# A change to a kernel

A Trainium2 kernel in Tile. Each change is traced through the code before it is run; then its result is given, and at the end why.

## The inputs

From the reference program:

~~~python
D_MODEL = 1024
BATCH = 1
SEQ = 512
DEPTH = 1
HEAD_DIM = 64
FOX_HEADS = 8
MOBA_HEADS = 8
FOX_WIDTH = FOX_HEADS * HEAD_DIM
MOBA_WIDTH = MOBA_HEADS * HEAD_DIM
ROPE_DIM = HEAD_DIM // 4
ROPE_THETA = 500000.0
FOX_Q_BLOCK = 128
FOX_FORGET_BIAS = 2.0
MOBA_BLOCK = 256
MOBA_TOPK = 3
MOBA_Q_CHUNK = 32
RMS_EPS = 1e-6
IN_SPLITS = (FOX_WIDTH, FOX_WIDTH, FOX_WIDTH, FOX_WIDTH,
             MOBA_WIDTH, MOBA_WIDTH, MOBA_WIDTH, MOBA_WIDTH,
             D_MODEL, D_MODEL, FOX_HEADS)
IN_WIDTH = 4 * FOX_WIDTH + 4 * MOBA_WIDTH + 2 * D_MODEL + FOX_HEADS
kernel_name = "fox_moba_gated_hybrid"
_drawn_inputs = setup_inputs
def setup_inputs(seed: int = 0) -> dict:
    key = jax.random.key(seed)
    ks = jax.random.split(key, 12)
    f32 = jnp.float32
    x = jax.random.normal(ks[0], (BATCH, SEQ, D_MODEL), f32)
    norm_g = 1.0 + 0.02 * jax.random.normal(ks[1], (DEPTH, D_MODEL), f32)
    w_in = jax.random.normal(ks[2], (DEPTH, D_MODEL, IN_WIDTH), f32) * D_MODEL ** -0.5
    b_f = FOX_FORGET_BIAS + 0.1 * jax.random.normal(ks[3], (DEPTH, FOX_HEADS), f32)
    b_gate = 0.02 * jax.random.normal(ks[4], (DEPTH, 2, D_MODEL), f32)
    fox_q_g = 1.0 + 0.02 * jax.random.normal(ks[5], (DEPTH, HEAD_DIM), f32)
    fox_k_g = 1.0 + 0.02 * jax.random.normal(ks[6], (DEPTH, HEAD_DIM), f32)
    moba_q_g = 1.0 + 0.02 * jax.random.normal(ks[7], (DEPTH, HEAD_DIM), f32)
    moba_k_g = 1.0 + 0.02 * jax.random.normal(ks[8], (DEPTH, HEAD_DIM), f32)
    w_fox = jax.random.normal(ks[9], (DEPTH, FOX_WIDTH, D_MODEL), f32) * FOX_WIDTH ** -0.5
    w_moba = jax.random.normal(ks[10], (DEPTH, MOBA_WIDTH, D_MODEL), f32) * MOBA_WIDTH ** -0.5
    w_out = jax.random.normal(ks[11], (DEPTH, D_MODEL, D_MODEL), f32) * D_MODEL ** -0.5
    return {"x": x, "norm_g": norm_g, "w_in": w_in, "b_f": b_f, "b_gate": b_gate,
            "fox_q_g": fox_q_g, "fox_k_g": fox_k_g, "moba_q_g": moba_q_g,
            "moba_k_g": moba_k_g, "w_fox": w_fox, "w_moba": w_moba, "w_out": w_out}
def setup_inputs(seed=0):
    import zlib
    import numpy as np
    out = dict(_drawn_inputs(seed))
    spreads = {}
    factors = {'norm_g': 8.0,
     'b_f': 6.431,
     'b_gate': 8.0,
     'fox_q_g': 8.0,
     'fox_k_g': 8.0,
     'moba_q_g': 8.0,
     'moba_k_g': 8.0}
    for name, (base, spread) in spreads.items():
        noise = np.random.default_rng([zlib.crc32(name.encode()), seed]).standard_normal(out[name].shape)
        drawn = base * np.exp(spread * noise) if base else spread * noise
        out[name] = __import__('jax').numpy.asarray(drawn.astype(out[name].dtype))
    for name, factor in factors.items():
        out[name] = (out[name] * factor).astype(out[name].dtype)
    return out
~~~

## The kernel

This version passes the check below. Parts that the changes do not touch are left out, as marked.

~~~python
from contextlib import ExitStack
import concourse.bass as bass
import concourse.tile as tile
from concourse import mybir
from concourse._compat import with_exitstack
F32 = mybir.dt.float32
F32R = mybir.dt.float32r
AF = mybir.ActivationFunctionType
OP = mybir.AluOpType
AX = mybir.AxisListType
P = 128
S = 512
D = 1024
NT = S // P
KT = D // P
HD = 64
CW = 256
EPS = 1e-6
NEG = -3.0e38
WARM = 8
WR = 4
C_NG, C_BG, C_FQ, C_FK, C_MQ, C_MK, C_BF, C_GQ, C_GK, C_END = 0, 8, 24, 25, 26, 27, 28, 36, 52, 68
@with_exitstack
def fox_moba_kernel(ctx: ExitStack, tc, xT, x, w_in, w_fl, w_fox, w_moba, w_out, cst, rope, out):
    nc = tc.nc
    V, A, G, T = nc.vector, nc.scalar, nc.gpsimd, nc.tensor
    con = ctx.enter_context(tc.tile_pool(name="con", bufs=1))
    sb = ctx.enter_context(tc.tile_pool(name="sb", bufs=1))
    dr = ctx.enter_context(tc.tile_pool(name="dr", bufs=1, space=bass.MemoryType.DRAM))
    ps = ctx.enter_context(tc.tile_pool(name="ps", bufs=1, space=bass.MemoryType.PSUM))
    stage = {}
    def enter(name):
        if stage:
            stage.pop("guard").__exit__(None, None, None)
        stage["guard"] = tc.tile_pool(name=name, bufs=1, reuse_waits="tile")
        stage["pool"] = stage["guard"].__enter__()
    def t2(tag, bufs, name, shape=(P, 512), dt=F32):
        pool = stage["pool"] if tag in ("qs", "pt", "pc", "ys") else sb
        return pool.tile(list(shape), dt, name=name, tag=tag, bufs=bufs)
    def pst(tag, bufs, name):
        return ps.tile([P, 512], F32, name=name, tag=tag, bufs=bufs)
    def pj(name):
        return pst("pj", 2, name)
    def tp(name):
        return pst("tp", 3, name)
    XT, RAW = {}, {}
    def first_loads():
        def xt(eng, k):
            XT[k] = t2("y", 15, f"xt{k}")
            eng.dma_start(out=XT[k], in_=xT[:, k, :])
        def w(k0, k1):
            hf = k0 // 4
            if hf not in RAW:
                RAW[hf] = sb.tile([P, 4, CW], F32, name=f"wr_fqa{hf}", tag="wr", bufs=WR)
            nc.sync.dma_start(out=RAW[hf][:, k0 - 4 * hf:k1 - 4 * hf], in_=w_in[0, :, k0:k1, :])
# ... lines 56 to 66 left out
    cs = con.tile([P, C_END], F32, name="cs")
    rp = con.tile([P, NT, 32], F32, name="rp")
    wfl = con.tile([P, KT, 8], F32, name="wfl")
    def col(c, n=1):
        return cs[:, c:c + n]
    ident = con.tile([P, P], F32, name="ident")
    triU = con.tile([P, P], F32, name="triU")
    ones = con.tile([P, P], F32, name="ones")
    mask = con.tile([P, 512], F32, name="mask")
# ... lines 76 to 86 left out
    G.affine_select(ident, ones, pattern=[[1, P]], compare_op=OP.is_equal, fill=0.0,
                    base=0, channel_multiplier=-1)
    G.affine_select(triU, ones, pattern=[[1, P]], compare_op=OP.is_ge, fill=0.0,
                    base=0, channel_multiplier=-1)
# ... lines 91 to 93 left out
    Gh = con.tile([P, KT, S], F32R, name="Gh")
    Gl = con.tile([P, KT, S], F32R, name="Gl")
    Z = {}
    def split_x(*ks):
        for k in ks:
            xt = XT[k]
            zh, zl = Z[k] = [stage["pool"].tile([P, S], F32R, name=f"Z{hl}{k}") for hl in "hl"]
            A.activation(zh, xt, AF.Copy, scale=col(C_NG + k))
            V.scalar_tensor_tensor(zl, xt, col(C_NG + k), zh.bitcast(F32), op0=OP.mult, op1=OP.subtract)
    chunks = {}
    def split(src, n, name, half=False):
        hi = sb.tile([P, 4, 264], F32R, name=f"wh_{name}", tag="wh", bufs=4)
        lo = sb.tile([P, 4, 264], F32R, name=f"wl_{name}", tag="wl", bufs=4)
        A.activation(hi[:, :, 0:n], src, AF.Copy)
        for eng, q in ((V, slice(0, 2)), (G, slice(2, 4))) if half else ((V, slice(0, 4)),):
            eng.tensor_tensor(out=lo[:, q, 0:n], in0=src[:, q], in1=hi[:, q, 0:n].bitcast(F32), op=OP.subtract)
        return hi, lo
    def load_fl(name, c0, hf):
        raw = sb.tile([P, 4, CW], F32, name=f"wr_{name}{hf}", tag="qk", bufs=4)
        nc.sync.dma_start(out=raw, in_=w_in[c0 // CW, :, 4 * hf:4 * hf + 4, :])
        hi, lo = split(raw, CW, f"{name}{hf}")
        f = wfl[:, 4 * hf:4 * hf + 4, :]
        A.activation(hi[:, :, CW:264], f, AF.Copy)
        V.tensor_tensor(out=lo[:, :, CW:264], in0=f, in1=hi[:, :, CW:264].bitcast(F32), op=OP.subtract)
        chunks.setdefault(name, []).append((hi, lo))
    def first_split(hf, between):
        raw = RAW[hf]
        hi = sb.tile([P, 4, 264], F32R, name=f"wh_fqa{hf}", tag="wh", bufs=4)
        lo = sb.tile([P, 4, 264], F32R, name=f"wl_fqa{hf}", tag="wl", bufs=4)
# ... lines 123 to 131 left out
    COLS = {}
# ... lines 133 to 141 left out
    HALF = [False]
    loads, preps, first_prep = [], [], {}
    done = {"loads": 0, "preps": 0}
    def pump(i):
        while True:
            j = done["loads"]
            if j < len(loads) and (j < WR or loads[j - WR][1] < done["preps"]):
                loads[j][0]()
                done["loads"] += 1
            elif done["preps"] < len(preps) and done["preps"] <= i + 3:
                preps[done["preps"]]()
                done["preps"] += 1
            else:
                return
    def stream(name):
        first_prep[name] = len(preps)
        if name[0] == "G":
            group(name)
            return
        if name == "WO":
            group_o()
            return
        w, n, cnt = ((w_fox, int(name[2]), 1) if name[:2] == "wf" else (w_moba, int(name[2]), 1) if name[:2] == "wm"
                     else (w_in, COLS[name] // CW, 2))
        for hf in range(cnt):
            raw = {}
            def load(hf=hf, raw=raw):
                raw[0] = sb.tile([P, 4, CW], F32, name=f"wr_{name}{hf}", tag="wr", bufs=WR)
                nc.sync.dma_start(out=raw[0], in_=w[n, :, 4 * hf:4 * hf + 4, :])
            def prep(hf=hf, raw=raw):
                chunks.setdefault(name, []).append(split(raw[0], CW, f"{name}{hf}", HALF[0] and name[1] in "qkvz"))
            loads.append((load, len(preps)))
            preps.append(prep)
    ms2 = con.tile([P, NT, 2], F32, name="ms2")
    mm = con.tile([P, NT], F32, name="mm")
    r = con.tile([P, NT], F32, name="r")
    e2 = con.tile([P, NT], F32, name="e2")
    mh = con.tile([P, 8], F32, name="mh")
    def x_stats():
        G.memset(mh, -0.5)
        for t in range(NT):
            for hf in range(2):
                xt = t2("y", 15, f"x{t}{hf}")
                nc.sync.dma_start(out=xt, in_=x[t * P:(t + 1) * P, hf * 512:(hf + 1) * 512])
                j = t2("u", 4, "junk")
                A.activation(j, xt, AF.Square, accum_out=ms2[:, t, hf:hf + 1])
        V.tensor_add(mm, ms2[:, :, 0], ms2[:, :, 1])
        V.tensor_scalar(mm, mm, 1.0 / D, EPS, op0=OP.mult, op1=OP.add)
        V.tensor_scalar(e2, mm, EPS, None, op0=OP.mult)
        G.tensor_tensor(out=r, in0=mm, in1=mh[:, :NT], op=OP.pow)
    rbc = con.tile([P, S], F32, name="rbc")
    def norm_row():
        p = pst("lg", 2, "p_rbc")
        for t in range(NT):
            T.transpose(p[:, t * P:(t + 1) * P], r[:, t:t + 1].to_broadcast([P, P]), ident)
        A.activation(rbc, p, AF.Copy)
    def normalise(*ks):
        for k in ks:
            V.scalar_tensor_tensor(XT[k], XT[k], col(C_NG + k), rbc, op0=OP.mult, op1=OP.mult)
            A.activation(Gh[:, k, :], XT[k], AF.Copy)
            V.tensor_tensor(out=Gl[:, k, :], in0=XT[k], in1=Gh[:, k, :].bitcast(F32), op=OP.subtract)
    HT = S // 2
    S_dram = [dr.tile([4, P, 4, HT], F32, name=f"s_dram{hl}") for hl in "hl"]
    S_AT = {"S3": 0, "S2": 1, "S1": 2, "S4": 3}
    SB = []
    def make_sums(k):
        def tl(tag, dt=F32):
            return t2("y", 15, f"sum_{tag}", dt=dt)
# ... lines 210 to 213 left out
        V.tensor_tensor(out=s3, in0=a[:, 0:HT], in1=a[:, HT:S], op=OP.subtract)
        V.tensor_tensor(out=s1, in0=b[:, HT:S], in1=a[:, HT:S], op=OP.subtract)
# ... lines 216 to 223 left out
        def store():
            for d, t in out:
                A.dma_start(out=d, in_=t)
        return store
    def load_sums():
        for i in range(4):
            SB.append([stage["pool"].tile([P, 4, HT], F32R, name=f"S{i}{hl}") for hl in "hl"])
            for d, t in zip(S_dram, SB[i]):
                nc.gpsimd.dma_start(out=t.bitcast(F32), in_=d[i])
    def left(what, k):
        if what[0] == "S":
            return [x[:, k] for x in SB[S_AT[what]]]
        t, kk = int(what[1]) - 1, 4 * (int(what[2]) - 1) + k
        return [x[:, kk, t * HT:(t + 1) * HT] for x in (Gh, Gl)]
    QN, VT = {}, {}
    xf = con.tile([P, NT, 8], F32, name="xf")
    def mm3(o, pairs, lo_first=False):
        n = len(pairs)
        for i, (a, b) in enumerate(pairs):
            T.matmul(o, a, b, start=(i == 0), stop=(i == n - 1))
    def unit_mm(p, name, t, hfs=(0, 1), first=True, last=True):
        n = 264 if name == "fka" else CW
        for hf in hfs:
            hi, lo = chunks[name][hf]
            for k in range(4):
                kk = 4 * hf + k
                st = slice(t * P, (t + 1) * P)
                T.matmul(p[:, :n], Gh[:, kk, st], hi[:, k, :n], start=(kk == 0), stop=False)
                T.matmul(p[:, :n], Gh[:, kk, st], lo[:, k, :n], start=False, stop=False)
                T.matmul(p[:, :n], Gl[:, kk, st], hi[:, k, :n], start=False, stop=(kk == KT - 1))
    def evac_qk(p, name, t):
        if name not in QN:
            QN[name] = sb.tile([P, NT, CW], F32, name=f"qn_{name}", tag="qk", bufs=4)
        A.activation(QN[name][:, t, :], p[:, :CW], AF.Copy)
        if name == "fka":
            V.scalar_tensor_tensor(xf[:, t, :], p[:, CW:264], r[:, t:t + 1], col(C_BF, 8),
                                   op0=OP.mult, op1=OP.add)
        if t % 2:
            norm_qk(name, slice(t - 1, t + 1))
            if name[0] == "m":
                do_rope(name, slice(t - 1, t + 1))
    def norm_qk(name, ts):
        qn = QN[name][:, ts, :]
        sq = t2("u", 4, "sq", (P, 2, CW))
        ss = sb.tile([P, 2, 4], F32, name="ss", tag="ss", bufs=4)
        ff = sb.tile([P, 2, 4], F32, name="ff", tag="ff", bufs=4)
        A.activation(sq, qn, AF.Square)
        V.tensor_reduce(out=ss, in_=sq.rearrange("p t (h d) -> p t h d", d=HD), axis=AX.X, op=OP.add)
# ... lines 272 to 276 left out
        G.tensor_tensor(out=f2, in0=ss.rearrange("p t h -> p (t h)"), in1=mh, op=OP.pow)
        q3 = qn.rearrange("p t (h d) -> p (t h) d", d=HD)
        G.tensor_tensor(out=q3, in0=q3, in1=f2[:, :, None].to_broadcast([P, 8, HD]), op=OP.mult)
    def evac_v(p, name, t):
        if name not in VT:
            VT[name] = sb.tile([P, NT, 4, P], F32R, name=f"v_{name}", tag="v", bufs=2)
        v = VT[name]
        pv = p[:, :CW].rearrange("p (h d) -> p h d", d=HD)
        A.activation(v[:, t, :, 0:HD], pv, AF.Copy)
        V.tensor_tensor(out=v[:, t, :, HD:P], in0=pv, in1=v[:, t, :, 0:HD].bitcast(F32), op=OP.subtract)
    CA = {}
    def rope_tables():
        nc.sync.dma_start(out=rp, in_=rope)
        for nm, c in (("mq", C_GQ), ("mk", C_GK)):
            tab = con.tile([P, NT, 32], F32, name=f"tab_{nm}")
            g = col(c, 16)
            G.tensor_tensor(out=tab[:, :, 0:16], in0=rp[:, :, 0:16],
                            in1=g[:, None, :].to_broadcast([P, NT, 16]), op=OP.mult)
            G.tensor_tensor(out=tab[:, :, 16:24], in0=rp[:, :, 16:24],
                            in1=g[:, None, 8:16].to_broadcast([P, NT, 8]), op=OP.mult)
            G.tensor_tensor(out=tab[:, :, 24:32], in0=rp[:, :, 24:32],
                            in1=g[:, None, 0:8].to_broadcast([P, NT, 8]), op=OP.mult)
            CA[nm] = tab
    def do_rope(name, ts):
        qn = QN[name][:, ts, :].rearrange("p t (h d) -> p t h d", d=HD)
        tab = CA[name[:2]]
        ra = stage["pool"].tile([P, 2, 4, 16], F32, name="ra", tag="ra", bufs=2)
        rb = stage["pool"].tile([P, 2, 4, 16], F32, name="rb", tag="rb", bufs=1)
        G.tensor_tensor(out=ra, in0=qn[:, :, :, 0:16],
                        in1=tab[:, ts, None, 0:16].to_broadcast([P, 2, 4, 16]), op=OP.mult)
        G.tensor_tensor(out=rb[:, :, :, 0:8], in0=qn[:, :, :, 8:16],
                        in1=tab[:, ts, None, 16:24].to_broadcast([P, 2, 4, 8]), op=OP.mult)
        G.tensor_tensor(out=rb[:, :, :, 8:16], in0=qn[:, :, :, 0:8],
                        in1=tab[:, ts, None, 24:32].to_broadcast([P, 2, 4, 8]), op=OP.mult)
        G.tensor_tensor(out=qn[:, :, :, 0:16], in0=ra, in1=rb, op=OP.add)
    def first_qk(name, tags):
        banks = [pst(tg, n, f"{name}_{i}") for i, (tg, n) in enumerate(tags)]
        n = 264 if name == "fka" else CW
        for kk in range(KT):
            hi, lo = chunks[name][kk // 4]
            k = kk % 4
            for t in range(NT):
                st = slice(t * P, (t + 1) * P)
                T.matmul(banks[t][:, :n], Z[kk][0][:, st], hi[:, k, :n], start=(kk == 0), stop=False)
                T.matmul(banks[t][:, :n], Z[kk][0][:, st], lo[:, k, :n], start=False, stop=False)
                T.matmul(banks[t][:, :n], Z[kk][1][:, st], hi[:, k, :n], start=False, stop=(kk == KT - 1))
        return banks
    def unit(name, t):
        def go():
            p = pj(f"pj_{name}{t}")
            unit_mm(p, name, t)
            if name[1] == "v":
                evac_v(p, name, t)
            else:
                evac_qk(p, name, t)
        return go
    def tr_mm(p, name, c):
        cc = slice(c * P, (c + 1) * P)
        for hf in range(2):
            hi, lo = chunks[name][hf]
            for k in range(4):
                kk = 4 * hf + k
                gh, gl = Z[kk] if name[0] == "f" else (Gh[:, kk, :], Gl[:, kk, :])
                T.matmul(p, hi[:, k, cc], gh, start=(kk == 0), stop=False)
                T.matmul(p, hi[:, k, cc], gl, start=False, stop=False)
                T.matmul(p, lo[:, k, cc], gh, start=False, stop=(kk == KT - 1))
    ZS = {}
# ... lines 344 to 358 left out
    LR = con.tile([64, S], F32R, name="LR")
    KLt, Q2t = {}, {}
    def zero_kl():
        for o in range(2):
            Q2t[o] = stage["pool"].tile([P, S], F32R, name=f"Q2{o}")
        for b in range(2):
            for o in range(2):
                KLt.setdefault(o, []).append(stage["pool"].tile([P, S], F32R, name=f"KL{o}{b}"))
        for o in range(2):
            rows = slice(HD, P) if o == 0 else slice(0, HD)
            for tl in KLt[o] + [Q2t[o]]:
                G.memset(tl[rows, :].bitcast(F32), 0.0)
    FG = []
    def forget_exp():
        f2 = xf.rearrange("p t h -> p (t h)")
        FG.extend(stage["pool"].tile([P, NT * 8], F32, name=f"fg_{i}") for i in range(7))
        na, e = FG[:2]
        V.tensor_scalar(na, f2, -1.0, None, op0=OP.mult)
        V.tensor_tensor(out=na, in0=na, in1=f2, op=OP.min)
        A.activation(e, na, AF.Exp)
    def forget():
# ... lines 380 to 382 left out
        pre = stage["pool"].tile([P, NT, 8], F32, name="fg_pre")
        V.tensor_scalar(d, e, 2.0, None, op0=OP.add)
        V.reciprocal(d, d)
        V.tensor_tensor(out=s, in0=e, in1=d, op=OP.mult)
        V.tensor_tensor(out=s2, in0=s, in1=s, op=OP.mult)
# ... lines 388 to 390 left out
        V.scalar_tensor_tensor(acc, acc, 1.0, s, op0=OP.add, op1=OP.mult)
        V.tensor_scalar(lf, f2, 0.0, None, op0=OP.min)
# ... lines 393 to 400 left out
        c8 = stage["pool"].tile([P, NT, 8], F32, name="c8")
        ch = stage["pool"].tile([P, NT, 8], F32R, name="ch")
        cl = stage["pool"].tile([P, NT, 8], F32R, name="cl")
        V.tensor_scalar(c8, pc[:, :n].rearrange("p (t h) -> p t h", h=8), 8.0, None, op0=OP.mult)
        V.tensor_copy(ch, c8)
        V.tensor_tensor(out=cl, in0=c8, in1=ch.bitcast(F32), op=OP.subtract)
# ... lines 407 to 417 left out
    def moba_begin():
        for o in range(2):
            rows = slice(HD, HD + 32) if o == 0 else slice(0, 32)
            for tl in KLt[o]:
                G.memset(tl[rows, :].bitcast(F32), 0.0)
    Y = {}
    mkn = con.tile([P, 16, 4], F32, name="negm")
    rs = con.tile([P, 16, 4], F32, name="rsum")
    ri = con.tile([P, 16, 4], F32, name="rinv")
    R_dram = dr.tile([16, NT, P], F32, name="r_dram")
    def attn_group(br, half, gq, gk):
        fox = br == "f"
        qn, kn = QN[f"{br}q{half}"], QN[f"{br}k{half}"]
        hb = 4 * (half == "b") + (0 if fox else 8)
        last = br + half == "mb"
        st = {}
        def Tr(pr):
            def go():
                pq, pk = tp("p_qT"), tp("p_kT")
                for t in range(NT):
                    T.transpose(pq[:, t * P:(t + 1) * P], qn[:, t, pr * P:(pr + 1) * P], ident)
                for t in range(NT):
                    T.transpose(pk[:, t * P:(t + 1) * P], kn[:, t, pr * P:(pr + 1) * P], ident)
                for o in range(2):
                    h = 2 * pr + o
                    me, ot = (slice(0, HD), slice(HD, P)) if o == 0 else (slice(HD, P), slice(0, HD))
                    qs = t2("qs", 4, "QS", dt=F32R)
                    kh = t2("qs", 4, "KH", dt=F32R)
                    kl = KLt[o][pr]
                    A.activation(qs[me, :], pq[me, :], AF.Copy, scale=gq[me, :])
                    V.scalar_tensor_tensor(qs[ot, :], pq[me, :], gq[me, :], qs[me, :].bitcast(F32),
                                           op0=OP.mult, op1=OP.subtract)
                    A.activation(kh[me, :], pk[me, :], AF.Copy, scale=gk[me, :])
                    nc.scalar.dma_start(out=kh[ot, :].bitcast(F32), in_=kh[me, :].bitcast(F32))
                    V.scalar_tensor_tensor(kl[me, :], pk[me, :], gk[me, :], kh[me, :].bitcast(F32),
                                           op0=OP.mult, op1=OP.subtract)
                    q2 = qs
                    if fox:
                        q2 = Q2t[o]
                        lr = slice(HD, HD + 4) if o == 0 else slice(0, 4)
                        hh = hb + h
                        nc.sync.dma_start(out=q2[lr, :].bitcast(F32), in_=LR[hh:32:8, :].bitcast(F32))
                        nc.sync.dma_start(out=kl[lr, :].bitcast(F32), in_=LR[32 + hh:64:8, :].bitcast(F32))
                        nc.scalar.dma_start(out=q2[me, :].bitcast(F32), in_=qs[me, :].bitcast(F32))
                    st[h] = (qs, kh, kl, q2)
            return go
        def Aa(h):
            def go():
                qs, kh, kl, q2 = st[h]
                hh = hb + h
                pts = []
                for i in range(NT):
                    n = P * (i + 1)
                    lg = pst("lg", 2, "lg")
                    qt = slice(i * P, (i + 1) * P)
                    T.matmul(lg[:, :n], qs[:, qt], kh[:, :n], start=True, stop=False)
                    T.matmul(lg[:, :n], q2[:, qt], kl[:, :n], start=False, stop=True)
                    pt = stage["pool"].tile([P, n], F32, name=f"p{i}", tag=f"p{i}", bufs=2)
                    V.tensor_tensor_reduce(pt, lg[:, :n], mask[:, 512 - n:512], -0.125, 3.0e38,
                                           op0=OP.add, op1=OP.min, accum_out=mkn[:, hh, i:i + 1])
                    A.activation(pt, pt, AF.Exp, bias=mkn[:, hh, i:i + 1], scale=-1.0,
                                 accum_out=rs[:, hh, i:i + 1])
                    pts.append(pt)
                st[h] = pts
                if h % 2:
                    inverse_sums(h // 2)
                elif h:
                    sums_in(0)
            return go
        def inverse_sums(pr):
            h0 = hb + 2 * pr
            V.reciprocal(ri[:, h0:h0 + 2, :], rs[:, h0:h0 + 2, :])
        def sums_out(pr):
            h0 = hb + 2 * pr
            p = tp("p_ri")
            T.transpose(p[:8, :P], ri[:, h0:h0 + 2, :].rearrange("p h t -> p (h t)"), ident)
            rt = sb.tile([8, P], F32, name="rinv_t", tag="rinv_t", bufs=1)
            A.activation(rt, p[:8, :P], AF.Copy, scale=0.5)
            A.dma_start(out=R_dram[h0:h0 + 2].rearrange("h t p -> (h t) p"), in_=rt)
        def sums_in(pr):
            if last and pr:
                return
            rb = st["r", pr] = stage["pool"].tile([P, S], F32, name="rinv_bc", tag="rinv_bc", bufs=1)
            for o in range(2):
                A.dma_start(out=rb[o * HD:(o + 1) * HD, :],
                            in_=R_dram[hb + 2 * pr + o].rearrange("t p -> (t p)").partition_broadcast(HD))
        def Bb(h):
            def go():
                pts, vt = st[h], VT[f"{br}v{half}"]
                o = h % 2
                pv = pst("pv", 1, "pv")
                def blk(dst, i, j):
                    T.transpose(dst, pts[i][:, j * P:(j + 1) * P], ident)
                def spl(p, n):
                    tag, w, bufs = ("pt", 512, 4) if n == 512 else ("pc", 256, 2)
                    hi = t2(tag, bufs, "pth", (P, w), F32R)
                    lo = t2(tag, bufs, "ptl", (P, w), F32R)
                    A.activation(hi[:, :n], p[:, :n], AF.Copy)
                    V.tensor_tensor(out=lo[:, :n], in0=p[:, :n], in1=hi[:, :n].bitcast(F32), op=OP.subtract)
                    return hi, lo
                def pvm(j, hl, c0, n, start, stop):
                    T.matmul(pv[:, P * j:P * j + n], vt[:, j, h, :], hl[0][:, c0:c0 + n], start=start, stop=False)
                    T.matmul(pv[:, P * j:P * j + n], vt[:, j, h, :], hl[1][:, c0:c0 + n], start=False, stop=stop)
                pa = tp("p_a")
                for i in range(4):
                    blk(pa[:, i * P:(i + 1) * P], i, 0)
                pb = tp("p_b")
                for i in range(1, 4):
                    blk(pb[:, (i - 1) * P:i * P], i, 1)
                blk(pb[:, 384:512], 3, 3)
                ha = spl(pa, 512)
                hbb = spl(pb, 512)
                pc = tp("p_cc")
                for i in range(2, 4):
                    blk(pc[:, (i - 2) * P:(i - 1) * P], i, 2)
                hc = spl(pc, 256)
                pvm(0, ha, 0, 512, True, False)
                pvm(1, hbb, 0, 384, False, False)
                pvm(3, hbb, 384, 128, False, False)
                pvm(2, hc, 0, 256, False, True)
                pr = h // 2
                if o == 0:
                    st["y", pr] = t2("u", 4, "ypair") if last and pr else t2("ys", 1, "ypair")
                y = st["y", pr]
                me, ot = (slice(0, HD), slice(HD, P)) if o == 0 else (slice(HD, P), slice(0, HD))
                sh = t2("u", 4, "ysh")
                A.activation(sh[me, :], pv[ot, :], AF.Copy)
                V.tensor_tensor(out=y[me, :], in0=pv[me, :], in1=sh[me, :], op=OP.add)
                if o == 0 and not (last and pr):
                    sums_out(pr)
                elif pr:
                    sums_in(1)
            return go
        def Yp(pr):
            def go():
                y = st["y", pr]
                gp = 2 * (half == "b") + pr
                yh = t2("y", 15, f"yh{br}{gp}", dt=F32R)
                yl = t2("y", 15, f"yl{br}{gp}", dt=F32R)
                if last and pr:
                    zr, rb = ZS[br, gp], pst("lg", 2, "p_rinv")
                    h0 = hb + 2 * pr
                    rw = t2("u", 4, "rinv_w")
                    for o in range(2):
                        G.tensor_scalar(rw.rearrange("p (t o d) -> p t o d", o=2, d=HD)[:, :, o, :],
                                        ri[:, h0 + o, :, None].to_broadcast([P, NT, HD]), 0.5, None, op0=OP.mult)
                    for t in range(NT):
                        T.transpose(rb[:, t * P:(t + 1) * P], rw[:, t * P:(t + 1) * P], ident)
                    V.tensor_tensor(out=zr, in0=zr, in1=rb, op=OP.mult)
                else:
                    zr = st["r", pr]
                    G.tensor_tensor(out=zr, in0=ZS[br, gp], in1=zr, op=OP.mult)
                V.tensor_tensor(out=y, in0=y, in1=zr, op=OP.mult)
                A.activation(yh, y, AF.Copy)
                V.tensor_tensor(out=yl, in0=y, in1=yh.bitcast(F32), op=OP.subtract)
                Y[br, gp] = (yh, yl)
            return go
        return ([Tr(0)], [Aa(0), Aa(1), Tr(1), Bb(0), Aa(2), Bb(1), Yp(0), Aa(3)], [Bb(2), Bb(3)], [Yp(1)])
    FS, MG = {}, {}
    def br_mm(p, name, br, c):
        hi, lo = chunks[name][0]
        cc = slice(c * P, (c + 1) * P)
        for k in range(4):
            yh, yl = Y[br, k]
            T.matmul(p, hi[:, k, cc], yh, start=(k == 0), stop=False)
            T.matmul(p, hi[:, k, cc], yl, start=False, stop=False)
            T.matmul(p, lo[:, k, cc], yh, start=False, stop=(k == 3))
    def unit_f(i, c):
        def go():
            j = 2 * i + c
            p = pj(f"pf{j}")
            br_mm(p, f"wf{i}", "f", c)
            if j == 0:
                f = sb.tile([P, 4, S], F32, name="f03", tag="v", bufs=2)
                FS[0], FS[1] = f[:, 0:2, :], f[:, 2:4, :]
            elif j in (4, 6):
                FS[j // 2] = sb.tile([P, 2, S], F32, name=f"f{j}", tag="qk", bufs=4)
            A.activation(FS[i][:, c, :], p, AF.Copy)
        return go
    SG = {}
    PRODUCTS = (("A11", 1), ("S3", 3), ("A12", 2), ("S2", 1), ("S1", 1), ("A22", 3), ("S4", 1))
    groups = {}
    def group(name):
        ga, i = name[1] == "A", int(name[2])
        wa, wb = (f"g{'a' if ga else 'b'}{i}", f"g{'a' if ga else 'b'}{i + 2}")
        st = {}
        R, B = {}, {}
        base = len(preps)
        def plus(o, a, b):
            V.tensor_tensor(out=o, in0=a, in1=b, op=OP.add)
        def rows(nm, hf):
            return w_in[COLS[nm] // CW, :, 4 * hf:4 * hf + 4, :]
        def load(key, nm, hf):
            def go():
                R[key] = sb.tile([P, 4, CW], F32, name=f"wr_{nm}{hf}", tag="wr", bufs=WR)
                nc.sync.dma_start(out=R[key], in_=rows(nm, hf))
                if key == "12":
                    G.dma_start(out=R[key], in_=rows(wb, 1), accum_op=OP.add)
            return go
        def prep(n):
            def go():
                if n == 3:
                    plus(R["12"], R["22"], R["11"])
                elif n == 5:
                    plus(R["21"], R["21"], R["12"])
                key = ("11", "12", "21", "12", "11", "21", "22")[n]
                B[n] = split(R[key], CW, f"{name}{n}")
                if n == 0:
                    G.dma_start(out=R["11"], in_=rows(wb, 0), accum_op=OP.add)
            return go
        for key, nm, hf, last in (("11", wa, 0, 4), ("12", wb, 0, 5), ("22", wb, 1, 6), ("21", wa, 1, 5)):
            loads.append((load(key, nm, hf), base + last))
        preps.extend(prep(n) for n in range(7))
        def product(n):
            what, b = PRODUCTS[n]
            if n < 3:
                st[b] = pst(("pj", "tp", "tp")[b - 1], (2, 3, 3)[b - 1], f"pb{b}_{name}")
            p = st[b]
            hi, lo = B[n]
            for c in range(2):
                o = p[:, c * HT:(c + 1) * HT]
                cc = slice(c * P, (c + 1) * P)
                for k in range(4):
                    lh, ll = left(what, k)
                    T.matmul(o, hi[:, k, cc], lh, start=(n < 3 and c == 0 and k == 0), stop=False,
                             skip_group_check=True)
                    T.matmul(o, hi[:, k, cc], ll, start=False, stop=False, skip_group_check=True)
                    T.matmul(o, lo[:, k, cc], lh, start=False, stop=(k == 3), skip_group_check=True)
        def two(a):
            return a.rearrange("p (c t) -> p c t", t=HT)
        def keep(n, b):
            st["e", n] = stage["pool"].tile([P, S], F32, name=f"e{n}_{name}", tag="e", bufs=3)
            A.activation(st["e", n], st[b], AF.Copy)
        def add(u, half, n, b):
            V.tensor_tensor(out=u[:, :, half * HT:(half + 1) * HT], in0=two(st[b]), in1=two(st["e", n]), op=OP.add)
        def evac(n):
            if n == 0:
                if ga or i == 0:
                    u = [sb.tile([P, 2, S], F32, name=f"u{name}{q}", tag="qk", bufs=4) for q in range(2)]
                else:
                    v4 = sb.tile([P, 4, S], F32, name=f"u{name}", tag="v", bufs=2)
                    u = [v4[:, 0:2, :], v4[:, 2:4, :]]
                st["u"] = u
                keep(1, 1)
            elif n == 1:
                keep(3, 3)
            elif n == 2:
                add(st["u"][0], 0, 1, 2)
            elif n == 3:
                keep(2, 1)
            elif n == 4:
                add(st["u"][1], 1, 3, 1)
            elif n == 5:
                add(st["u"][0], 1, 2, 3)
                finish(0)
            else:
                finish(1)
        def finish(q):
            u, j0 = st["u"][q], 2 * i + 4 * q
            bg = C_BG + (0 if ga else 8)
            for c in range(2):
                if q == 0:
                    A.activation(u[:, c, :], u[:, c, :], AF.Sigmoid, bias=col(bg + j0 + c))
                else:
                    A.activation(u[:, c, 0:HT], two(st[1])[:, c, :], AF.Sigmoid, bias=col(bg + j0 + c), scale=-1.0)
                    A.activation(u[:, c, HT:S], u[:, c, HT:S], AF.Sigmoid, bias=col(bg + j0 + c), scale=-1.0)
            if ga:
                f = FS[j0 // 2]
                V.tensor_tensor(out=f, in0=u, in1=f, op=OP.mult)
            else:
                SG[j0 // 2] = u
        def unit(n):
            def go():
                product(n)
                evac(n)
            return go
        groups[name] = [unit(n) for n in range(7)]
    def unit_m(i, c):
        def go():
            merge_a(i, c)
            merge_b(i, c)
        return go
    def merge_a(i, c):
        if True:
            j = 2 * i + c
            p = pj(f"pm{j}")
            br_mm(p, f"wm{i}", "m", c)
            u = SG[i][:, c, :]
            V.tensor_tensor(out=u, in0=p, in1=u, op=OP.mult)
            V.tensor_tensor(out=u, in0=u, in1=FS[i][:, c, :], op=OP.add)
    def merge_b(i, c):
        if True:
            j = 2 * i + c
            u = SG[i][:, c, :]
            n = HT if j < 4 else S
            tiles = [stage["pool"].tile([P, S], F32R, name=f"mg{j}{q}", tag="mg", bufs=6) if i % 2
                     else t2("y", 15, f"mg{j}{q}", dt=F32R) for q in range(n // HT)]
            mh_, ml_ = (tiles[0][:, 0:HT], tiles[0][:, HT:S]) if j < 4 else tiles
            A.activation(mh_, u[:, 0:n], AF.Copy)
            V.tensor_tensor(out=ml_, in0=u[:, 0:n], in1=mh_.bitcast(F32), op=OP.subtract)
            MG[j] = (mh_, ml_)
    O_AT = {"S3": (0, HT), "S1": (0, 0), "S2": (4, 0), "S4": (4, HT)}
    def so(what, hl):
        k, c = O_AT[what]
        return (Gh, Gl)[hl][:, k:k + 4, c:c + HT]
    SF = {}
    def sum_o(m, what):
        a, b = SG[m], SG[m + 2]
        x, y, op = {"S1": (a[:, :, HT:S], b[:, :, HT:S], OP.add), "S2": (SF.get((m, "S1")), a[:, :, 0:HT], OP.subtract),
                    "S4": (b[:, :, 0:HT], SF.get((m, "S2")), OP.subtract),
                    "S3": (a[:, :, 0:HT], a[:, :, HT:S], OP.subtract)}[what]
        f = SF[m, what] = stage["pool"].tile([P, S], F32, name=f"so_{what}{m}", tag="sf", bufs=4).rearrange("p (k t) -> p k t", t=HT)
        V.tensor_tensor(out=f, in0=x, in1=y, op=op)
    def parts_o(m, what):
        f = SF[m, what]
        hi, lo = (so(what, q)[:, 2 * m:2 * m + 2, :] for q in range(2))
        A.activation(hi, f, AF.Copy)
        V.tensor_tensor(out=lo, in0=f, in1=hi.bitcast(F32), op=OP.subtract)
    O_PRODUCTS = (("A11", "11", 1), ("A12", "21", 2), ("S4", "22", 4), ("S3", "T3", 3), ("S2", "T2", 1),
                  ("S1", "T1", 1), ("A22", "T4", 3))
    def group_o():
        R, B, b, e = {}, {}, {}, {}
        base = len(preps)
        def src(key, c):
            k0, n0 = 4 * (int(key[0]) - 1) + 2 * c, 2 * (int(key[1]) - 1)
            return w_out[n0:n0 + 2, :, k0:k0 + 2, :].rearrange("n p k c -> p n (k c)")
        def wide(t):
            return t.rearrange("p a b -> p (a b)")[:, 0:1024]
        def dst(key, c):
            return wide(R[key, c]).rearrange("p (n k) -> p n k", n=2)
        def load(key, c, pool=sb):
            tag, bufs = ("wr", WR) if pool is sb else ("wx", 4)
            R[key, c] = pool.tile([P, 4, CW], F32, name=f"wr_o{key}{c}", tag=tag, bufs=bufs)
            nc.sync.dma_start(out=dst(key, c), in_=src(key, c))
        def minus(key, c, plus):
            A.activation(R[key, c], R[key, c], AF.Copy, scale=-1.0)
            G.dma_start(out=dst(key, c), in_=src(plus, c), accum_op=OP.add)
        def sub(key, c, x, y):
            V.tensor_tensor(out=wide(R[key, c]), in0=wide(R[x, c]), in1=wide(R[y, c]), op=OP.subtract)
        def prep(n, c):
            def go():
                key = ("11", "21", "22", "12", "22", "11", "21")[n]
                if (n, c) == (2, 0):
                    hi, lo = (stage["pool"].tile([P, 4, CW], F32R, name=f"w{q}_o{n}{c}") for q in "hl")
                else:
                    hi, lo = (sb.tile([P, 4, 264], F32R, name=f"w{q}_o{n}{c}", tag=f"w{q}", bufs=4) for q in "hl")
                A.activation(wide(hi), wide(R[key, c]), AF.Copy)
                V.tensor_tensor(out=wide(lo), in0=wide(R[key, c]), in1=wide(hi).bitcast(F32), op=OP.subtract)
                B[n, c] = [wide(t).rearrange("p (n k c) -> p n k c", n=2, c=CW) for t in (hi, lo)]
                if n == 0:
                    minus("11", c, "12")
# ... lines 769 to 773 left out
        def late_loads():
            for key in ("22", "12"):
                for c in range(2):
                    load(key, c, stage["pool"])
            for c in range(2):
                minus("12", c, "22")
        def left_o(what, k, t):
            if what[0] == "S":
                return [so(what, q)[:, k, t * P:(t + 1) * P] for q in range(2)]
            t0 = HT * (int(what[1]) - 1) + t * P
            return [z[:, t0:t0 + P] for z in MG[4 * (int(what[2]) - 1) + k]]
# ... lines 785 to 800 left out
        def keep(at, tq, cq):
            e[at] = sb.tile([P, 2, S], F32, name=f"eo{at}", tag="qk", bufs=4)
            for t in range(2):
                A.activation(e[at][:, t, :], b[at][t], AF.Copy)
                t0 = tq * HT + t * P
                G.dma_start(out=e[at][:, t, :], in_=x[t0:t0 + P, cq * 512:(cq + 1) * 512], accum_op=OP.add)
        def result(bb, ee, tq, cq, parts=1):
            for t in range(2):
                o = t2("u", 4, "ot")
                t0 = tq * HT + t * P
                n = 512 // (parts if t else 1)
                for c in range(0, 512, n):
                    V.tensor_tensor(out=o[:, c:c + n], in0=b[bb][t][:, c:c + n], in1=e[ee][:, t, c:c + n], op=OP.add)
                    eng = nc.scalar if c == 0 else nc.sync
                    eng.dma_start(out=out[t0:t0 + P, cq * 512 + c:cq * 512 + c + n], in_=o[:, c:c + n])
        def evac(n):
            if n == 0:
                keep(1, 0, 0)
            elif n == 1:
                result(2, 1, 0, 0)
            elif n == 2:
                keep(4, 0, 1)
            elif n == 3:
                keep(3, 1, 1)
            elif n == 4:
                b[6] = b[1]
                keep(6, 1, 0)
            elif n == 5:
                pass
            else:
                result(3, 6, 1, 0, 2)
        groups["out"] = result
        groups["product"], groups["evac"] = product, evac
        groups["sub"] = lambda *key: [sub(key[0], c, *key[1:]) for c in range(2)]
        groups["WO"] = late_loads
    order = ["fqa", "fka", "fza", "fzb", "fva", "fqb", "fkb", "fvb", "mqa", "mka", "mva", "mza", "mqb", "mkb", "mvb", "mzb", "wf0", "wf1", "wf2", "wf3",
             "GA0", "GA1", "GB0", "wm0", "wm2",
             "GB1", "wm1", "wm3", "WO"]
    for nm in order[2:]:
        stream(nm)
    def units(name):
        k = name[:2]
        if k[0] == "G":
            return groups[name]
        if k == "wf":
            return [unit_f(int(name[2]), c) for c in range(2)]
        if k == "wm":
            i = int(name[2])
            return [unit_m(i, c) if i % 2 == 0 else (lambda c=c: merge_a(i, c)) for c in range(2)]
        if k[1] == "z":
            return [unit_z(name, c) for c in range(2)]
        return [unit(name, t) for t in range(4)]
    def filler(names):
        res = []
        for nm in names:
            for n, u in enumerate(units(nm)):
                def go(i=first_prep[nm] + (n if nm[0] == "G" else 0), u=u):
                    pump(i)
                    u()
                res.append(go)
        return res
    def last_on(engine):
        return next(i for i in reversed(nc.cur_bb.bb.instructions) if i.engine == engine)
    def inter(a, b):
        n, m = len(a), len(b)
        ia = ib = 0
        while ia < n or ib < m:
            if ib >= m or (ia < n and ia * m <= ib * n):
                a[ia]()
                ia += 1
            else:
                b[ib]()
                ib += 1
    def seq(names):
        for u in filler(names):
            u()
    first_split(0, ((0,), (1, 2), (3, 4)))
    first_split(1, ((5, 6), (7,)))
    nc.sync.dma_start(out=wfl, in_=w_fl)
    load_fl("fka", COLS["fka"], 0)
    load_fl("fka", COLS["fka"], 1)
    b1 = first_qk("fqa", (("pj", 2), ("pj", 2), ("lg", 2), ("lg", 2)))
    b2 = first_qk("fka", (("tp", 3), ("tp", 3), ("tp", 3), ("pv", 1)))
    x_stats()
    for t in range(NT):
        evac_qk(b1[t], "fqa", t)
    for t in range(NT):
        evac_qk(b2[t], "fka", t)
    forget_exp()
    norm_row()
    pump(0)
    fz = filler(["fza", "fzb"])
    for k, u in enumerate(fz):
        u()
        if k < 3:
            normalise(*range(3 * k, min(3 * k + 3, 8)))
    forget()
    seq(["fva"])
    enter("attention")
    zero_kl()
    rope_tables()
    plan = (("f", "a", C_FQ, C_FK, ["fqb", "fkb", "fvb", "mqa"]),
            ("f", "b", C_FQ, C_FK, ["mka", "mva", "mza"]),
            ("m", "a", C_MQ, C_MK, ["mqb", "mkb", "mvb"]),
            ("m", "b", C_MQ, C_MK, ["mzb", "wf0", "wf1", "wf2"]))
    head, body, tail, gate = attn_group("f", "a", col(C_FQ), col(C_FK))
    head[0]()
    for n in range(4):
        nxt = []
        def following(n=n, nxt=nxt):
            br, half, cq, ck = plan[n + 1][:4]
            if n == 1:
                moba_begin()
            nxt.extend(attn_group(br, half, col(cq), col(ck)))
            nxt[0][0]()
        fill = filler(plan[n][4])
        if n == 0:
            for k in range(4):
                store = []
                at = 3 * k + 5
                def with_sums(u=fill[at], k=k, store=store):
                    u()
                    with tc.issue_after(last_on(mybir.EngineType.DVE)):
                        store.append(make_sums(k))
                def with_store(u=fill[at + 1], store=store):
                    u()
                    store[0]()
                fill[at], fill[at + 1] = with_sums, with_store
        inter(body + ([following] if n < 3 else []) + tail, fill)
        if n < 3:
            body, tail = nxt[1][:1] + gate + nxt[1][1:], nxt[2]
            gate = nxt[3]
    seq(["wf3"])
    enter("gates")
    load_sums()
    fill = filler(["GA0", "GA1", "GB0"])
    for n, u in enumerate(fill):
        u()
        if n == 2:
            gate[0]()
    seq(["wm0", "wm2", "GB1"])
    enter("end")
    groups["WO"]()
    prep, product, evac, sub, result = (groups[k] for k in ("prep", "product", "evac", "sub", "out"))
    def behind():
        return tc.issue_after(last_on(mybir.EngineType.DVE))
    m1, m3 = filler(["wm1"]), filler(["wm3"])
    if True:
        m1[0]()
        prep(0)
# ... lines 951 to 1000 left out
def _layout(inputs):
# ... lines 1002 to 1009 left out
    cst[:, C_FQ] = np.tile(a["fox_q_g"].reshape(HD), 2)
    cst[:, C_FK] = np.tile(a["fox_k_g"].reshape(HD), 2)
    for c, cg, nm in ((C_MQ, C_GQ, "moba_q_g"), (C_MK, C_GK, "moba_k_g")):
        g = a[nm].reshape(HD)
        cst[:, c] = np.tile(np.concatenate([np.ones(16, f), g[16:]]), 2)
# ... lines 1015 to 1021 left out
    def pack(w):
        k, n = w.shape[0] // P, w.shape[1] // CW
        return w.reshape(k, P, n, CW).transpose(2, 1, 0, 3)
# ... lines 1025 to 1031 left out
_OUTS = [((S, D), "float32")]
def kernel(**inputs):
# ... lines 1034 to 1040 left out
    for name, a in _layout(inputs).items():
        arrays[f"in_{name}_dram"] = a
        args.append(nc.dram_tensor(f"in_{name}_dram", a.shape, _mybir.dt.from_np(a.dtype), kind="ExternalInput").ap())
    for i, (shape, dtype) in enumerate(_OUTS):
        dt = _mybir.dt.from_np(_np.dtype(dtype))
        args.append(nc.dram_tensor(f"out_{i}_dram", shape, dt, kind="ExternalOutput").ap())
# ... lines 1047 to 1051 left out
~~~

## The check

Each version is built for the chip and then run in the instruction-level simulator with its race detector on. The run must end, and the outputs must be finite and agree with the reference within bounds. A version can fail by a data race, a semaphore race, a deadlock, NaN or inf, wrong values, a read of memory that it has not written, or a refusal by the build. The simulator fills memory that was never written with NaN and refuses most reads of bytes that still belong to an earlier tile. Tile gives a tile its slot at its first write; tiles of one tag take their slots in the order in which the code first writes them, while other ready work may be reordered; a deadlock over slots is found when the kernel is built.

## Change 1, to the kernel above

~~~diff
--- before.py
+++ after.py
@@ -492,12 +492,12 @@
             p = tp("p_ri")
             T.transpose(p[:8, :P], ri[:, h0:h0 + 2, :].rearrange("p h t -> p (h t)"), ident)
             rt = sb.tile([8, P], F32, name="rinv_t", tag="rinv_t", bufs=1)
-            A.activation(rt, p[:8, :P], AF.Copy, scale=0.5)
+            A.activation(rt, p[:8, :P], AF.Copy, scale=-0.5 if last else 0.5)
             A.dma_start(out=R_dram[h0:h0 + 2].rearrange("h t p -> (h t) p"), in_=rt)
-        def sums_in(pr):
-            if last and pr:
+        def sums_in(pr, again=fox):
+            if not again:
                 return
-            rb = st["r", pr] = stage["pool"].tile([P, S], F32, name="rinv_bc", tag="rinv_bc", bufs=1)
+            rb = st["r", pr] = stage["pool"].tile([P, S], F32, name="rinv_bc", tag="rinv_bc", bufs=1 if fox else 2)
             for o in range(2):
                 A.dma_start(out=rb[o * HD:(o + 1) * HD, :],
                             in_=R_dram[hb + 2 * pr + o].rearrange("t p -> (t p)").partition_broadcast(HD))
@@ -537,13 +537,13 @@
                 pvm(2, hc, 0, 256, False, True)
                 pr = h // 2
                 if o == 0:
-                    st["y", pr] = t2("u", 4, "ypair") if last and pr else t2("ys", 1, "ypair")
+                    st["y", pr] = t2("ys", 1, "ypair") if fox else t2("y", 15, "ypair")
                 y = st["y", pr]
                 me, ot = (slice(0, HD), slice(HD, P)) if o == 0 else (slice(HD, P), slice(0, HD))
                 sh = t2("u", 4, "ysh")
                 A.activation(sh[me, :], pv[ot, :], AF.Copy)
                 V.tensor_tensor(out=y[me, :], in0=pv[me, :], in1=sh[me, :], op=OP.add)
-                if o == 0 and not (last and pr):
+                if o == 0:
                     sums_out(pr)
                 elif pr:
                     sums_in(1)
@@ -554,24 +554,17 @@
                 gp = 2 * (half == "b") + pr
                 yh = t2("y", 15, f"yh{br}{gp}", dt=F32R)
                 yl = t2("y", 15, f"yl{br}{gp}", dt=F32R)
-                if last and pr:
-                    zr, rb = ZS[br, gp], pst("lg", 2, "p_rinv")
-                    h0 = hb + 2 * pr
-                    rw = t2("u", 4, "rinv_w")
-                    for o in range(2):
-                        G.tensor_scalar(rw.rearrange("p (t o d) -> p t o d", o=2, d=HD)[:, :, o, :],
-                                        ri[:, h0 + o, :, None].to_broadcast([P, NT, HD]), 0.5, None, op0=OP.mult)
-                    for t in range(NT):
-                        T.transpose(rb[:, t * P:(t + 1) * P], rw[:, t * P:(t + 1) * P], ident)
-                    V.tensor_tensor(out=zr, in0=zr, in1=rb, op=OP.mult)
-                else:
-                    zr = st["r", pr]
-                    G.tensor_tensor(out=zr, in0=ZS[br, gp], in1=zr, op=OP.mult)
+                if not fox:
+                    sums_in(pr, True)
+                zr = st["r", pr]
+                G.tensor_tensor(out=zr, in0=ZS[br, gp], in1=zr, op=OP.mult)
                 V.tensor_tensor(out=y, in0=y, in1=zr, op=OP.mult)
                 A.activation(yh, y, AF.Copy)
                 V.tensor_tensor(out=yl, in0=y, in1=yh.bitcast(F32), op=OP.subtract)
                 Y[br, gp] = (yh, yl)
             return go
+        if not fox:
+            return ([Tr(0)], [Aa(0), Aa(1), Tr(1), Bb(0), Aa(2), Bb(1), Aa(3)], [Bb(2), Bb(3)], [Yp(0), Yp(1)])
         return ([Tr(0)], [Aa(0), Aa(1), Tr(1), Bb(0), Aa(2), Bb(1), Yp(0), Aa(3)], [Bb(2), Bb(3)], [Yp(1)])
     FS, MG = {}, {}
     def br_mm(p, name, br, c):
@@ -598,8 +591,8 @@
     PRODUCTS = (("A11", 1), ("S3", 3), ("A12", 2), ("S2", 1), ("S1", 1), ("A22", 3), ("S4", 1))
     groups = {}
     def group(name):
-        ga, i = name[1] == "A", int(name[2])
-        wa, wb = (f"g{'a' if ga else 'b'}{i}", f"g{'a' if ga else 'b'}{i + 2}")
+        ga, gz, i = name[1] == "A", name[1] == "Z", int(name[2])
+        wa, wb = ("mza", "mzb") if gz else (f"g{'a' if ga else 'b'}{i}", f"g{'a' if ga else 'b'}{i + 2}")
         st = {}
         R, B = {}, {}
         base = len(preps)
@@ -646,13 +639,15 @@
         def two(a):
             return a.rearrange("p (c t) -> p c t", t=HT)
         def keep(n, b):
-            st["e", n] = stage["pool"].tile([P, S], F32, name=f"e{n}_{name}", tag="e", bufs=3)
+            st["e", n] = t2("y", 15, f"e{n}_{name}")
             A.activation(st["e", n], st[b], AF.Copy)
         def add(u, half, n, b):
             V.tensor_tensor(out=u[:, :, half * HT:(half + 1) * HT], in0=two(st[b]), in1=two(st["e", n]), op=OP.add)
         def evac(n):
             if n == 0:
-                if ga or i == 0:
+                if gz:
+                    u = [stage["pool"].tile([P, 2, S], F32, name=f"zs{q}") for q in range(2)]
+                elif ga or i == 0:
                     u = [sb.tile([P, 2, S], F32, name=f"u{name}{q}", tag="qk", bufs=4) for q in range(2)]
                 else:
                     v4 = sb.tile([P, 4, S], F32, name=f"u{name}", tag="v", bufs=2)
@@ -674,6 +669,15 @@
                 finish(1)
         def finish(q):
             u, j0 = st["u"][q], 2 * i + 4 * q
+            if gz:
+                for c in range(2):
+                    s = t2("u", 4, "sg")
+                    ZS["m", 2 * q + c] = u[:, c, :]
+                    for h, p in enumerate((two(st[1])[:, c, :], u[:, c, HT:S]) if q else (u[:, c, :],)):
+                        cc = slice(h * HT, h * HT + HT) if q else slice(0, S)
+                        A.activation(s[:, cc], p, AF.Tanh, scale=-0.5 if q else 0.5)
+                        V.scalar_tensor_tensor(u[:, c, cc], s[:, cc], 1.0, p, op0=OP.add, op1=OP.mult)
+                return
             bg = C_BG + (0 if ga else 8)
             for c in range(2):
                 if q == 0:
@@ -833,8 +837,8 @@
         groups["product"], groups["evac"] = product, evac
         groups["sub"] = lambda *key: [sub(key[0], c, *key[1:]) for c in range(2)]
         groups["WO"] = late_loads
-    order = ["fqa", "fka", "fza", "fzb", "fva", "fqb", "fkb", "fvb", "mqa", "mka", "mva", "mza", "mqb", "mkb", "mvb", "mzb", "wf0", "wf1", "wf2", "wf3",
-             "GA0", "GA1", "GB0", "wm0", "wm2",
+    order = ["fqa", "fka", "fza", "fzb", "fva", "fqb", "fkb", "fvb", "mqa", "mka", "mva", "mqb", "mkb", "mvb", "wf0", "wf1", "wf2", "wf3",
+             "GZ0", "GA0", "GA1", "GB0", "wm0", "wm2",
              "GB1", "wm1", "wm3", "WO"]
     for nm in order[2:]:
         stream(nm)
@@ -899,10 +903,10 @@
     enter("attention")
     zero_kl()
     rope_tables()
-    plan = (("f", "a", C_FQ, C_FK, ["fqb", "fkb", "fvb", "mqa"]),
-            ("f", "b", C_FQ, C_FK, ["mka", "mva", "mza"]),
-            ("m", "a", C_MQ, C_MK, ["mqb", "mkb", "mvb"]),
-            ("m", "b", C_MQ, C_MK, ["mzb", "wf0", "wf1", "wf2"]))
+    plan = (("f", "a", C_FQ, C_FK), ("f", "b", C_FQ, C_FK), ("m", "a", C_MQ, C_MK), ("m", "b", C_MQ, C_MK))
+    rest = filler(["mka", "mva", "mqb", "mkb", "mvb", "wf0", "wf1", "wf2"])
+    fills = [filler(["fqb", "fkb", "fvb", "mqa"]), rest[:9], rest[9:17], rest[17:]]
+    late = []
     head, body, tail, gate = attn_group("f", "a", col(C_FQ), col(C_FK))
     head[0]()
     for n in range(4):
@@ -913,7 +917,7 @@
                 moba_begin()
             nxt.extend(attn_group(br, half, col(cq), col(ck)))
             nxt[0][0]()
-        fill = filler(plan[n][4])
+        fill = fills[n]
         if n == 0:
             for k in range(4):
                 store = []
@@ -928,16 +932,19 @@
                 fill[at], fill[at + 1] = with_sums, with_store
         inter(body + ([following] if n < 3 else []) + tail, fill)
         if n < 3:
-            body, tail = nxt[1][:1] + gate + nxt[1][1:], nxt[2]
+            if n == 2:
+                late.extend(gate)
+            body, tail = nxt[1][:1] + (gate if n < 2 else []) + nxt[1][1:], nxt[2]
             gate = nxt[3]
     seq(["wf3"])
     enter("gates")
     load_sums()
-    fill = filler(["GA0", "GA1", "GB0"])
-    for n, u in enumerate(fill):
+    seq(["GZ0"])
+    late.extend(gate)
+    for n, u in enumerate(filler(["GA0", "GA1", "GB0"])):
         u()
-        if n == 2:
-            gate[0]()
+        if n % 2 and late:
+            late.pop(0)()
     seq(["wm0", "wm2", "GB1"])
     enter("end")
     groups["WO"]()
~~~

### Trace

1. The diff, hunk by hunk.
- `sums_out`: the `rt` scale becomes -0.5 for the last group.
- `sums_in`: for non-fox groups it returns unless `again`; tag `rinv_bc` gets bufs 2.
- `Bb`: the moba `ypair` moves to tag `y` (15 slots); `sums_out` now runs for every even head.
- `Yp`: the PSUM path is removed, and moba calls `sums_in(pr, True)` there.
- Moba return tuple: the body has 7 entries and the gate is `[Yp(0), Yp(1)]`.
- `group`: new kind `GZ0` over `mza`, `mzb`; `keep` moves to tag `y`; `zs0`, `zs1` go in the stage pool; `finish` gains a Tanh branch.
- `order`: `mza`, `mzb` are dropped and `GZ0` comes before `GA0`.
- `plan` loses its fill names; `rest` is sliced at 9 and 17; `late` collects the moba gates.
- Main flow: `seq(["GZ0"])`, then `late` is popped on odd units.

2. Sign of the second half. The sigmoid path uses `scale=-1.0` for q == 1, so that half holds -z. In the new branch p = -z, and Tanh with scale -0.5 gives tanh(z/2). The product is (1 + tanh(z/2))·(-z). q == 1 fills `ZS["m", 2]` and `ZS["m", 3]`, which are gp 2 and 3, exactly half b of moba. The factor -0.5 from `scale=-0.5 if last else 0.5` turns this back into silu(z). For q == 0, both signs are positive. The algebra holds.

3. Operands in `finish`. The Vector instruction has `s` in SBUF and `p` either in PSUM (`two(st[1])[:, c, :]`) or in SBUF. At most one tensor input is in PSUM, as the Trainium skill's PSUM page requires. The output `u` is in SBUF, and for the SBUF case it equals the input elementwise. For c = 0 and 1, `s[:, cc]` is written by the Tanh before it is read. This closes.

4. Is R_dram written before it is read in moba? `Bb(0)` and `Bb(2)` call `sums_out(pr)`, writing `R_dram[h0:h0 + 2]`. The `ri` rows come from `inverse_sums(pr)` in `Aa(1)` and `Aa(3)`. `Aa(1)` precedes `Bb(0)` and `Aa(3)` precedes `Bb(2)`. The reads move to `Yp`, after both. These are tracked tiles, so the semaphores follow that order.

5. Gates over the loop. The initial gate is fa's `[Yp(1)]`. After n = 0 it sits in fb's body, and after n = 1 fb's sits in ma's body, since `n < 2`. After n = 2 ma's two go to `late`, and `late.extend(gate)` adds mb's two after `GZ0`. There are 21 units in GA0, GA1 and GB0, so odd n pops all four by n = 7, before `wm0` reads `Y["m", k]`. `ZS["m", …]` is written by then too.

6. The fill slices. `units` returns 4 entries for each q, k or v name and 2 for each `wf`. So `rest` is: mka 0–3, mva 4–7, mqb 8–11, mkb 12–15, mvb 16–19, wf0 to wf2 20–25. Then `rest[:9]` ends with mqb0. `rest[9:17]` is mqb1, mqb2, mqb3, mkb0, mkb1, mkb2, mkb3, mvb0. `rest[17:]` is mvb1, mvb2, mvb3 and six wf units.

7. Do the fills come before their readers? For n = 0, a has 8 + 1 + 2 = 11 entries, b has 16, and `following` is a[8]. It needs 8·16 = 128 <= 11·ib, so ib is 12; fqb and fkb are complete at 8. For n = 1, a has 9 + 1 + 2 = 12, b has 9, and `following` is a[9]. It needs 81 <= 12·ib, so ib is 7; mka is complete at 4, and mqa was complete in n = 0.

8. For n = 2, the body is `nxt[1][:1] + gate + nxt[1][1:]` = Aa(0), fb's Yp(1), Aa(1), Tr(1), Bb(0), Aa(2), Bb(1), Aa(3), which is 8. With `following` and two tail entries, n = 11, and m = 8. The rule is `ia * m <= ib * n`:
- a0; 8 <= 0 is false, b0; 8 <= 11, a1.
- 16 <= 11 is false, b1; 16 <= 22, a2.
- 24 <= 22 is false, b2; 24 <= 33, a3; 32 <= 33, a4.
- 40 <= 33 is false, b3; 40 <= 44, a5.
- 48 <= 44 is false, b4; 48 <= 55, a6.
- 56 <= 55 is false, b5; 56 <= 66, a7.
- 64 <= 66 is true, so a8 = `following` runs with ib = 6.

9. What has been written then? b0 to b5 are mqb1, mqb2, mqb3, mkb0, mkb1, mkb2. b6 = mkb3 has not been traced. `following` calls `attn_group("m", "b", …)`, which finds `QN["mkb"]` (created by mkb0), then `nxt[0][0]()` runs `Tr(0)`. That loop is `for t in range(NT): T.transpose(pk[:, t * P:(t + 1) * P], kn[:, t, pr * P:(pr + 1) * P], ident)`. At t = 3 it reads `kn[:, 3, 0:128]`. The only first writer is `A.activation(QN[name][:, t, :], p[:, :CW], AF.Copy)` with t = 3, inside mkb3, which comes later in the code. Besides, `norm_qk` and `do_rope` for blocks 2 and 3 run only at t = 3, so block 2 is raw.

10. Can dependency tracking repair that? It follows the traced order: mkb3's write after the transpose becomes a write after a read, so the write waits for the read. The bytes at t = 3 lie in a `qk` slot (4 slots) reused from an earlier tile; mkb's own writes cover only t = 0 to 2. The read therefore meets bytes still owned by an earlier tile, on every schedule. In the old schedule b had 12 units, a had 12, and `following` at a[9] had ib = 9, past mkb3 at 8, so that order was sound.

11. The n = 3 slice. a has 7 + 2 = 9, b has 9, so they alternate: Aa(0), mvb1, Aa(1), mvb2, Tr(1), mvb3, Bb(0). `VT["mvb"]` is complete before `Bb(0)` reads all j. This one closes.

12. Space and the omitted lines. `zs0` and `zs1` add 8 KiB to the gates pool while three `e` slots (6 KiB) leave it; the full total cannot be formed here. The omitted parts of `product` and `norm_qk` do not write block 3 of mkb outside its unit.

13. Weighing: the signs, R_dram order, gates and mvb hold. The n = 2 interleave starts mb's `Tr(0)` one fill unit too early, and block 3 of `QN["mkb"]` is read before any write. That is certain on any schedule and precedes the output. The forecast is a refused read of unwritten or earlier-tile bytes.

Verdict before the run: it reads memory that it has not written, or goes out of bounds (chance of passing: 4 in 100).

### Result

The version deadlocked.

~~~text
DeadlockException: Deadlock detected!
Tile e2_GB1_4783 (needed by I-4784, InstActivation from kernel.py::643) is waiting for a slot of tag 'y' of pool 'sb' (bufs=15); all of that tag's slots are held by e3_GB1_4716, mg00_4589, mg10_4607, mg40_4629, mg41_4630, mg50_4648, mg51_4649, yhm0_3909, yhm1_3986, yhm2_4057, yhm3_4133, ylm0_3910, ylm1_3987, ylm2_4058, ylm3_4134.
Tile wh_o00_4908 (needed by I-4910, InstActivation from kernel.py::768) is waiting for a slot of tag 'wh' of pool 'sb' (bufs=4); all of that tag's slots are held by wh_GB14_4685, wh_GB16_4751, wh_wm10_4785, wh_wm30_4816.
Tile pm3_4920 (needed by I-4921, InstMatmult from kernel.py::575) is waiting for a slot of tag 'pj' of pool 'ps' (bufs=2); all of that tag's slots are held by pb1_GB1_4657, pm2_4893.
If the tiles on a line above must be live at the same time, raise bufs= for their tag or give some of them another tag.
  line 1054, in kernel: with _tile.TileContext(nc, schedule_with_timeline_sim=True) as tc:
~~~

## Trying a fix

The first line holds the fault: `e2_GB1` finds all 15 `y` slots held by eight `yhm`/`ylm` tiles, six `mg` tiles from `wm0` and `wm2`, and `e3_GB1`. Product 4 adds S1 into bank 1, so it must wait until `keep(2, 1)` has copied that bank; `e3` is freed only by `evac(4)`, after product 4. One free slot cannot hold both. The new `t2("y", 15, ...)` in `keep` caused it. The `wh` and `pj` lines follow from the stalled group. Two slots are needed without enlarging a pool; `u` has four equal slots, otherwise used here only by the brief `sg`. Steps 8 and 9 also hold: `following` comes after six fills, before mkb3, so the slices must move too.

~~~diff
--- before.py
+++ after.py
@@ -640,5 +640,5 @@
             return a.rearrange("p (c t) -> p c t", t=HT)
         def keep(n, b):
-            st["e", n] = t2("y", 15, f"e{n}_{name}")
+            st["e", n] = t2("u", 4, f"e{n}_{name}")
             A.activation(st["e", n], st[b], AF.Copy)
         def add(u, half, n, b):
@@ -906,5 +906,5 @@
     plan = (("f", "a", C_FQ, C_FK), ("f", "b", C_FQ, C_FK), ("m", "a", C_MQ, C_MK), ("m", "b", C_MQ, C_MK))
     rest = filler(["mka", "mva", "mqb", "mkb", "mvb", "wf0", "wf1", "wf2"])
-    fills = [filler(["fqb", "fkb", "fvb", "mqa"]), rest[:9], rest[9:17], rest[17:]]
+    fills = [filler(["fqb", "fkb", "fvb", "mqa"]), rest[:9], rest[9:18], rest[18:]]
     late = []
     head, body, tail, gate = attn_group("f", "a", col(C_FQ), col(C_FK))
~~~

Without `e` tiles, `y` peaks at 14 after `wm2`. In `u`, at most two `e` tiles are needed at once, and each `sg` frees after its product. No tile space is added. With nine fills against eleven entries, `following` needs 72 <= 11·ib, so ib is 7 and mkb3 is done; mvb2 and mvb3 still precede the last `Bb(0)`. A fault in the silu group or the late gates, hidden by the deadlock, remains the main risk, a modest one. Chance of passing: 85 in 100.

The patched version passed the check.

The run confirms both edits together: the slot cycle is gone and `following` now comes after mkb3. Neither edit was tested alone, so the slice edit, traced by count, is not separately proven; the patched version was not run on a chip. The patch cures the fault and keeps the change except `keep`'s move to tag `y` and the bound between two of the fill slices. It gives up some freedom: `e` and `sg` tiles now share four slots and may wait for each other. The peak of 14 for `y` holds from the gates stage on, not for the whole kernel. It and the count for `u` rest on the printed lines; the left-out lines were not counted. No further printed place shows the slip.

## Why change 1 failed

By the check's slot rule, a tile must wait when its tag's slots are all held. The code's bank order closes the cycle here. Before the change, `e` had its own three slots in `stage["pool"]`.

The second fault has another rule: Tile orders accesses as traced, so a read traced before its data's first write is not made to wait. Twelve fill units in the n = 2 plan protected it before.

On a chip. The build stops while the instructions are being ordered, so no program exists and nothing reaches a chip.

The trace in hindsight. Step 1 noted "`keep` moves to tag `y`", and no later step visited it. Step 12 weighed the three `e` slots only as bytes and never counted live tiles. Counting the `t2("y", 15, …)` tiles alive at GB1, from `Yp`, `merge_b` and `keep`, would have shown one slot too few.

The count in steps 8 and 9 survives a recount. How that fault would have failed by itself was not run. In the patched version `rest[9:18]` puts seven units before `following`, and mkb3 is the seventh. Step 13 erred in ranking this fault first without looking for a slot deadlock, which stops the build before the simulator runs.

To carry over. When a change moves a tile to a shared tag, list every tile of that tag still live at each later first write, and check whether the release of a slot depends on the very instruction that waits for one, for instance through a PSUM bank that accumulates again.
